# A change to a kernel

A Trainium2 kernel in Tile. Each change is traced through the code before it is run; then its result is given, and at the end why.

## The inputs

From the reference program:

~~~python
D_MODEL = 1024
BATCH = 1
SEQ = 1024
DEPTH = 1
N_MIXERS = 2
D_FF = 4 * D_MODEL
EPS = 1e-6
GLA_HEADS = 4
GLA_DK = D_MODEL // 2
GLA_DV = D_MODEL
GLA_HEAD_K = GLA_DK // GLA_HEADS
GLA_HEAD_V = GLA_DV // GLA_HEADS
GLA_GATE_RANK = 16
GLA_GATE_NORM = 16.0
GLA_CHUNK = 64
GLA_IN = 2 * GLA_DK + 2 * GLA_DV + GLA_GATE_RANK
FOX_HEADS = 16
FOX_HEAD_DIM = D_MODEL // FOX_HEADS
FOX_BLOCK = 128
FOX_IN = 3 * D_MODEL + FOX_HEADS + D_MODEL
kernel_name = "gla_fox_interleaved_hybrid"
_drawn_inputs = setup_inputs
def setup_inputs(seed: int = 0) -> dict:
    key = jax.random.key(seed)
    ks = jax.random.split(key, 24)
    f32 = jnp.float32
    nrm = lambda k, shape, fan_in: jax.random.normal(k, shape, f32) * (fan_in ** -0.5)
    gain = lambda k, n: 1.0 + 0.05 * jax.random.normal(k, (n,), f32)
    return {
        "x": jax.random.normal(ks[0], (BATCH, SEQ, D_MODEL), f32),
        "l0_norm_mix": gain(ks[1], D_MODEL),
        "l0_w_in": nrm(ks[2], (D_MODEL, GLA_IN), D_MODEL),
        "l0_w_gk_up": nrm(ks[3], (GLA_GATE_RANK, GLA_DK), GLA_GATE_RANK),
        "l0_b_gk": 0.1 * jax.random.normal(ks[4], (GLA_DK,), f32),
        "l0_g_onorm": gain(ks[5], GLA_HEAD_V),
        "l0_w_out": nrm(ks[6], (GLA_DV, D_MODEL), GLA_DV),
        "l0_norm_ffn": gain(ks[7], D_MODEL),
        "l0_w_ff1": nrm(ks[8], (D_MODEL, D_FF), D_MODEL),
        "l0_w_ff2": nrm(ks[9], (D_FF, D_MODEL), D_FF),
        "l1_norm_mix": gain(ks[10], D_MODEL),
        "l1_w_in": nrm(ks[11], (D_MODEL, FOX_IN), D_MODEL),
        "l1_b_f": jax.random.uniform(ks[12], (FOX_HEADS,), f32, 1.0, 5.0),
        "l1_g_q": gain(ks[13], FOX_HEAD_DIM),
        "l1_g_k": gain(ks[14], FOX_HEAD_DIM),
        "l1_w_out": nrm(ks[15], (D_MODEL, D_MODEL), D_MODEL),
        "l1_norm_ffn": gain(ks[16], D_MODEL),
        "l1_w_ff1": nrm(ks[17], (D_MODEL, D_FF), D_MODEL),
        "l1_w_ff2": nrm(ks[18], (D_FF, D_MODEL), D_FF),
        "final_norm": gain(ks[19], D_MODEL),
    }
def setup_inputs(seed=0):
    import zlib
    import numpy as np
    out = dict(_drawn_inputs(seed))
    spreads = {}
    factors = {}
    for name, (base, spread) in spreads.items():
        noise = np.random.default_rng([zlib.crc32(name.encode()), seed]).standard_normal(out[name].shape)
        drawn = base * np.exp(spread * noise) if base else spread * noise
        out[name] = __import__('jax').numpy.asarray(drawn.astype(out[name].dtype))
    for name, factor in factors.items():
        out[name] = (out[name] * factor).astype(out[name].dtype)
    return out
~~~

## The kernel

This version passes the check below.

~~~python
from contextlib import ExitStack
import concourse.bass as bass
import concourse.tile as tile
from concourse import mybir
from concourse._compat import with_exitstack
from concourse.masks import make_identity
F32 = mybir.dt.float32
F32R = mybir.dt.float32r
BF16 = mybir.dt.bfloat16
U16 = mybir.dt.uint16
I32 = mybir.dt.int32
AF = mybir.ActivationFunctionType
ALU = mybir.AluOpType
P = 128
T = 1024
D = 1024
KT = D // P
TT = T // P
H = 4
DV = 256
FF = 4096
NF = FF // P
EPS = 1e-6
GN = 1.0 / 16.0
QS = 128.0 ** -0.5
MID = 63
LEVELS = (64, 32, 16, 8, 4, 2, 1)
RANGE = 960.0
def order_after(tc, inst, other, wait=True):
    kind = mybir.DependencyClass.Sync if wait else mybir.DependencyClass.NoSync
    tc.add_manual_dep(inst.ins, other.ins.name, mybir.DependencyInfo(kind, mybir.DependencyReason.DATA),
                      reason="order of phases")
@with_exitstack
def hybrid_trunk(ctx: ExitStack, tc: tile.TileContext, x, xT, w_head, w_r, w_gk, w_up,
                 w_out, w_ff1, w_ff2, vecs, g_fin, out):
    nc = tc.nc
    act, dve, pe, pool = nc.scalar, nc.vector, nc.tensor, nc.gpsimd
    sb = ctx.enter_context(tc.tile_pool(name="sb", bufs=1))
    ps = ctx.enter_context(tc.tile_pool(name="ps", bufs=1, space=bass.MemoryType.PSUM))
    BUFS = dict(big=4, raw=2, w8=3, v8=2, qk=5, og=8, L=2, t4=3, at=1, t2=1, c4=2,
                S=1, Shl=1, on=2, wup=1, st=8, mm=3, gl=5)
    SHAPE = dict(big=[P, 8, 512], raw=[P, 1024], w8=[P, 2, 1024], v8=[P, 2, 1024], qk=[P, 1024],
                 og=[P, 1024], L=[P, 2, 512], t4=[P, 2, 512], at=[P, 512], t2=[P, 2, 512],
                 c4=[P, 1024], S=[P, DV], Shl=[P, 2, DV], on=[P, DV], wup=[P, 512], st=[P, 8],
                 mm=[P, 512], gl=[P, 512])
    count = [0]
    def new(tag, dtype=F32):
        count[0] += 1
        pool_ = ps if tag in ("mm", "gl") else sb
        return pool_.tile(SHAPE[tag], dtype, tag=tag, bufs=BUFS[tag], name=f"{tag}{count[0]}")
    def f32(ap):
        return ap.bitcast(F32)
    def flat(ap):
        return ap.rearrange("p a b -> p (a b)")
    def mm(o, w, m, start, stop):
        pe.matmul(o, w, m, start=start, stop=stop)
    def mm3(o, whi, wlo, mhi, mlo, start, stop):
        mm(o, whi, mhi, start, False)
        mm(o, whi, mlo, False, False)
        mm(o, wlo, mhi, False, stop)
    def split(hi, lo, src):
        act.activation(hi, src, AF.Copy)
        dve.tensor_tensor(lo, src, f32(hi), op=ALU.subtract)
    vec = sb.tile([P, 30], F32, name="vec")
    nc.scalar.dma_start(vec[:, 0:22], vecs)
    act.preload_act_table_set("natural_log_exp_and_others")
    ones = sb.tile([P, P], F32, name="ones")
    dve.memset(ones, 1.0)
    g_mix, b_gk, g_on, g_ffn = vec[:, 0:8], vec[:, 8:12], vec[:, 12:14], vec[:, 14:22]
    one, eps, nb_gk = vec[:, 22:23], vec[:, 23:24], vec[:, 24:28]
    pool.memset(one, 1.0)
    pool.memset(eps, EPS)
    pool.tensor_scalar(nb_gk, b_gk, -1.0, None, op0=ALU.mult)
    ident = sb.tile([P, P], F32, name="ident")
    make_identity(nc, ident)
    cmask = sb.tile([P, 1, P], F32, name="cmask")
    pool.memset(cmask, 1.0)
    pool.affine_select(cmask[:, 0, :], cmask[:, 0, :], [[1, P]], ALU.is_ge, 0.0, base=0, channel_multiplier=-1)
    top = sb.tile([P, 8 * H], F32, name="top")
    def rstd_of(y, ss, n, cnt):
        m, t = new("st")[:, 0:n], new("st")[:, 0:n]
        act.activation(y, ss, AF.Ln, scale=1.0 / cnt, bias=eps)
        act.activation(y, y, AF.Exp, scale=-0.5)
        dve.tensor_scalar(m, ss, -0.5 / cnt, -0.5 * EPS, op0=ALU.mult, op1=ALU.add)
        if n == 1:
            dve.scalar_tensor_tensor(t, y, y, m, op0=ALU.mult, op1=ALU.mult)
        else:
            dve.tensor_tensor(t, y, y, op=ALU.mult)
            dve.tensor_tensor(t, t, m, op=ALU.mult)
        dve.scalar_tensor_tensor(y, t, 1.5, y, op0=ALU.add, op1=ALU.mult)
    def bc(ap, shape):
        return ap.to_broadcast(shape)
    dma = {}
    def unit(src, tag="w8"):
        raw = new("raw")
        hl = [new(tag, F32R), new(tag, F32R)] if tag == "c4" else new(tag, F32R)
        hi, lo = hl if tag == "c4" else (hl[:, 0, :], hl[:, 1, :])
        with tc.high_priority():
            dma["unit"] = nc.sync.dma_start(raw, src)
            split(hi, lo, raw)
        return hi, lo
    def run(general):
        stat = {n: sb.tile([P, w], F32, tag=n, bufs=1, name=f"{n}{int(general)}")
                for n, w in dict(ss1=8, rstd1=8, ss2=8, rstd2=8, rstd3=8).items()}
        ss1, rstd1, ss2, rstd2, rstd3 = (stat[n] for n in ("ss1", "rstd1", "ss2", "rstd2", "rstd3"))
        xs = [[new("big", F32R) for hl in range(2)] for hf in range(2)]
        def X(hf, hl, kt):
            return xs[hf][hl][:, kt, :]
        def xtok(t, hl, kt):
            return xs[t // 4][hl][:, kt, (t % 4) * P:(t % 4) * P + P]
        xraw = {}
        def scaled_x(kt, hf, raw):
            r, g = raw[:, hf * 512:(hf + 1) * 512], g_mix[:, kt:kt + 1]
            dve.tensor_scalar(X(hf, 0, kt), r, g, None, op0=ALU.mult)
            dve.scalar_tensor_tensor(X(hf, 1, kt), r, g, f32(X(hf, 0, kt)), op0=ALU.mult, op1=ALU.subtract)
        def load_x(kt):
            raw = new("og")
            order_after(tc, nc.sync.dma_start(raw, xT[kt * P:(kt + 1) * P, :]), dma["unit"], wait=False)
            for hf in range(2):
                scaled_x(kt, hf, raw)
        def first():
            xr, wr = new("og"), new("raw")
            w = new("w8", F32R)
            hi, lo = w[:, 0, :], w[:, 1, :]
            with tc.high_priority():
                nc.sync.dma_start(xr[:, 0:512], xT[0:P, 0:512])
                nc.sync.dma_start(wr[:, 0:512], w_head[0, 0][:, 0:512])
                nc.sync.dma_start(xr[:, 512:], xT[0:P, 512:])
                dma["unit"] = nc.sync.dma_start(wr[:, 512:], w_head[0, 0][:, 512:])
                for cs in (slice(0, 256), slice(256, 512)):
                    split(hi[:, cs], lo[:, cs], wr[:, cs])
                scaled_x(0, 0, xr)
                scaled_x(0, 1, xr)
                split(hi[:, 512:], lo[:, 512:], wr[:, 512:])
            return hi, lo
        pq = [new("mm") for _ in range(2)]
        pk = [new("mm"), new("gl")]
        pv = [new("gl") for _ in range(4)]
        rbc = new("c4")
        def qk_part(kt, w, hf, passes=(0, 1, 2)):
            for o, c0 in ((pq, 0), (pk, P)):
                for n in passes:
                    mm(o[hf], w[n // 2][:, c0:c0 + P], X(hf, n % 2, kt), kt == 0 and n == 0, kt == KT - 1 and n == 2)
        def v_part(kt, w, hf, passes=(0, 1, 2)):
            for t in range(4 * hf, 4 * hf + 4):
                o = pv[t // 2][:, (t % 2) * DV:(t % 2) * DV + DV]
                for n in passes:
                    mm(o, xtok(t, n % 2, kt), w[n // 2][:, 256:512],
                       kt == 0 and t % 2 == 0 and n == 0, kt == KT - 1 and t % 2 == 1 and n == 2)
        def token_rms():
            for t in range(TT):
                xr = new("og")
                nc.sync.dma_start(xr, x[t * P:(t + 1) * P, :])
                act.activation(xr, xr, AF.Square, accum_out=ss1[:, t:t + 1])
            rstd_of(rstd1, ss1, 8, D)
        def spread_rms():
            dg = new("t2")
            for hf in range(2):
                pb = new("gl")
                for c in range(4):
                    cs = slice(c * P, c * P + P)
                    dve.tensor_scalar(dg[:, hf, cs], ident, rstd1[:, hf * 4 + c:hf * 4 + c + 1], None, op0=ALU.mult)
                    mm(pb[:, cs], ones, dg[:, hf, cs], True, True)
                act.activation(rbc[:, hf * 512:(hf + 1) * 512], pb, AF.Copy)
        if not general:
            warm = new("gl")
            for _ in range(8):
                mm(warm[:, 0:P], ones, ones, True, True)
        for kt in range(KT):
            if kt == 0:
                u = first()
            else:
                if kt % 2 == 0:
                    u = unit(w_head[0, kt // 2])
                load_x(kt)
            w = [u[hl][:, (kt % 2) * 512:(kt % 2) * 512 + 512] for hl in range(2)]
            if kt == 0:
                for hf in range(2):
                    for n in (0, 2, 1):
                        qk_part(kt, w, hf, (n,))
                        v_part(kt, w, hf, (n,))
            elif kt == KT - 1:
                token_rms()
                v_part(kt, w, 0)
                v_part(kt, w, 1)
                qk_part(kt, w, 0)
            else:
                qk_part(kt, w, 0)
                v_part(kt, w, 0)
                qk_part(kt, w, 1)
                v_part(kt, w, 1)
        def half(hf):
            return slice(hf * 512, hf * 512 + 512)
        def evac_q(dst, hf, p_, scale):
            if scale is None:
                dve.tensor_tensor(dst[:, half(hf)], p_, rbc[:, half(hf)], op=ALU.mult)
            else:
                dve.scalar_tensor_tensor(dst[:, half(hf)], p_, scale, rbc[:, half(hf)], op0=ALU.mult, op1=ALU.mult)
        def new_v(h, hf):
            if h == 1 or h == 3 and hf == 1:
                return [new("og", F32R), new("og", F32R)]
            t = new("v8", F32R)
            return [t[:, 0, :], t[:, 1, :]]
        def evac_v(v8, t, p_):
            c = t % 4
            dst = [w[:, c * DV:(c + 1) * DV] for w in v8]
            act.activation(dst[0], p_, AF.Copy, scale=rstd1[:, t:t + 1])
            dve.scalar_tensor_tensor(dst[1], p_, rstd1[:, t:t + 1], f32(dst[0]), op0=ALU.mult, op1=ALU.subtract)
        q, k, A, v, og = {}, {}, {}, {}, {}
        for hf in range(2):
            v[0, hf] = new_v(0, hf)
            for t in range(4 * hf, 4 * hf + 4):
                evac_v(v[0, hf], t, pv[t // 2][:, (t % 2) * DV:(t % 2) * DV + DV])
        spread_rms()
        qk_part(KT - 1, w, 1)
        q[0], k[0] = new("qk"), new("qk")
        for hf in range(2):
            evac_q(q[0], hf, pq[hf], QS)
            evac_q(k[0], hf, pk[hf], None)
        wgr = new("og")
        nc.sync.dma_start(wgr[:, 0:128], w_gk)
        wgs = new("og", F32R)
        wgr3 = wgr[:, 0:128].rearrange("p (k r) -> p k r", r=16)
        wgs5 = wgs.rearrange("p (k g b r) -> p k g b r", k=8, g=4, b=2)
        for g in range(4):
            split(wgs5[:, :, g, 0, :], wgs5[:, :, g, 1, :], wgr3)
        wur = new("og")
        for g in range(8):
            nc.sync.dma_start(wur[g * 16:(g + 1) * 16, 0:512], w_up)
        wus = new("wup", F32R)
        act.activation(wus, wur[:, 0:512], AF.Copy)
        for r0 in (32, 96):
            rs = slice(r0, r0 + 32)
            dve.tensor_tensor(wus[rs, :], wur[rs, 0:512], f32(wus[rs, :]), op=ALU.subtract)
        gk = new("c4", F32R)
        for hf in range(2):
            pg = new("gl")
            for kt in range(KT):
                for hl in range(2):
                    mm(pg, wgs[:, kt * P:(kt + 1) * P], X(hf, hl, kt), kt == 0 and hl == 0, kt == KT - 1 and hl == 1)
            tg = new("t2")[:, 0, :]
            dve.tensor_tensor(tg, pg, rbc[:, half(hf)], op=ALU.mult)
            act.activation(gk[:, half(hf)], tg, AF.Copy)
            dve.tensor_tensor(gk[64:128, half(hf)], tg[64:128, :], f32(gk[64:128, half(hf)]), op=ALU.subtract)
        ops = {}
        state = {}
        def gate(h, hf):
            if hf == 0:
                A[h] = new("qk")
            zp = new("gl")
            mm(zp, wus[:, h * P:(h + 1) * P], gk[:, half(hf)], True, True)
            lr = new("t2")
            l, r = lr[:, 0, :], lr[:, 1, :]
            act.activation(l, zp, AF.Abs, bias=b_gk[:, h:h + 1])
            act.activation(l, l, AF.Exp, scale=-1.0)
            act.activation(l, l, AF.Ln, bias=one)
            act.activation(r, zp, AF.Relu, scale=-1.0, bias=nb_gk[:, h:h + 1])
            dve.tensor_tensor(r, r, l, op=ALU.add)
            ah = A[h][:, half(hf)]
            for c in range(4):
                cs = slice(c * P, c * P + P)
                dve.tensor_tensor_scan(ah[:, cs], ones, r[:, cs], 0.0, op0=ALU.mult, op1=ALU.add)
        def chunks(ap):
            return ap.rearrange("p (c t) -> p c t", t=P)
        def prep_fast(h, hf):
            a = chunks(A[h][:, half(hf)])
            L = new("L")
            lq, lk = L[:, 0, :], L[:, 1, :]
            dve.tensor_tensor(chunks(lq), a, bc(a[:, :, MID:MID + 1], [P, 4, P]), op=ALU.subtract)
            act.activation(lk, lq, AF.Exp, scale=GN)
            act.activation(lq, lq, AF.Exp, scale=-GN)
            e = state[h, hf] = new("st")
            e3 = e.rearrange("p (b c) -> p b c", b=2)
            act.activation(e3[:, 0, :].unsqueeze(2), a[:, :, MID:MID + 1], AF.Exp, scale=-GN)
            pool.tensor_copy(e3[:, 1, :].unsqueeze(2), chunks(lq)[:, :, P - 1:P])
            pool.tensor_copy(top[:, 8 * h + 4 * hf:8 * h + 4 * hf + 4].unsqueeze(2), a[:, :, P - 1:P])
            dve.tensor_tensor(lq, lq, q[h][:, half(hf)], op=ALU.mult)
            dve.tensor_tensor(lk, lk, k[h][:, half(hf)], op=ALU.mult)
            ops[h, hf] = lq, lk
        def scores_fast(h, hf):
            lq, lk = ops[h, hf]
            dp = new("gl")
            for c in range(4):
                cs = slice(c * P, c * P + P)
                mm(dp[:, cs], lk[:, cs], lq[:, cs], True, True)
            at = new("at")
            dve.tensor_tensor(chunks(at), chunks(dp), bc(cmask, [P, 4, P]), op=ALU.mult)
            finish_prep(h, hf, at, lq, lk)
        def finish_prep(h, hf, at, lq, lk):
            ah, qb, kd = (new("t4", F32R) for _ in range(3))
            split(ah[:, 0, :], ah[:, 1, :], at)
            split(qb[:, 0, :], qb[:, 1, :], lq)
            kp = new("gl")
            for c in range(4):
                cs = slice(c * P, c * P + P)
                pe.transpose(kp[:, cs], lk[:, cs], ident)
            split(kd[:, 0, :], kd[:, 1, :], kp)
            ops[h, hf] = ah, qb, kd
        def prep_general(h, hf):
            a = A[h][:, half(hf)]
            qh, kh = q[h][:, half(hf)], k[h][:, half(hf)]
            at = new("at")
            pool.memset(at, 0.0)
            dp = new("gl")
            for c in range(4):
                cs = slice(c * P, c * P + P)
                mm(dp[:, cs], kh[:, cs], qh[:, cs], True, True)
            dve.copy_predicated(chunks(at), bc(ident.bitcast(I32).unsqueeze(1), [P, 4, P]), chunks(dp))
            for s in LEVELS:
                nb = 64 // s
                L = new("L")
                lq, lk = L[:, 0, :], L[:, 1, :]
                a3 = a.rearrange("p (n t) -> p n t", t=2 * s)
                d3 = lq.rearrange("p (n t) -> p n t", t=2 * s)
                q3 = qh.rearrange("p (n t) -> p n t", t=2 * s)
                dve.tensor_tensor(d3, a3, bc(a3[:, :, s - 1:s], [P, 4 * nb, 2 * s]), op=ALU.subtract)
                act.activation(d3[:, :, s:], d3[:, :, s:], AF.Exp, scale=-GN)
                act.activation(d3[:, :, :s], d3[:, :, :s], AF.Exp, scale=GN)
                dve.tensor_tensor(lk, lq, kh, op=ALU.mult)
                dve.tensor_tensor(d3[:, :, s:], d3[:, :, s:], q3[:, :, s:], op=ALU.mult)
                lp = new("gl")
                for c in range(4):
                    mm(lp[:, c * 64:(c + 1) * 64], lk[:, c * P:(c + 1) * P], d3[:, c * nb:(c + 1) * nb, s:], True, True)
                a4 = at.rearrange("p (c n t) -> p c n t", c=4, t=2 * s)[:, :, :, s:]
                m4 = bc(level_mask[s].bitcast(U16).rearrange("p o (n t) -> p o n t", t=s), [P, 4, nb, s])
                dve.copy_predicated(a4, m4, lp[:, 0:256].rearrange("p (c n t) -> p c n t", c=4, t=s))
            L = new("L")
            lq, lk = L[:, 0, :], L[:, 1, :]
            act.activation(lq, a, AF.Exp, scale=-GN)
            e = state[h, hf] = new("st")
            e3 = e.rearrange("p (b c) -> p b c", b=2)
            pool.memset(e3[:, 0, :], 1.0)
            pool.tensor_copy(e3[:, 1, :].unsqueeze(2), chunks(lq)[:, :, P - 1:P])
            dve.tensor_tensor(lq, lq, qh, op=ALU.mult)
            dve.tensor_tensor(chunks(lk), chunks(a), bc(chunks(a)[:, :, P - 1:P], [P, 4, P]), op=ALU.subtract)
            act.activation(lk, lk, AF.Exp, scale=GN)
            dve.tensor_tensor(lk, lk, kh, op=ALU.mult)
            finish_prep(h, hf, at, lq, lk)
        def chunk(h, c):
            hf, cc = c // 4, c % 4
            (ah, qb, kd), v8 = ops[h, hf], v[h, hf]
            ks = slice(cc * P, cc * P + P)
            vs = slice(cc * DV, cc * DV + DV)
            o = new("gl")[:, 0:DV]
            S = state.get((h, "S"))
            if c < TT - 1:
                s_ = new("gl")[:, 0:DV]
                mm3(s_, kd[:, 0, ks], kd[:, 1, ks], v8[0][:, vs], v8[1][:, vs], True, True)
                e = state[h, hf].rearrange("p (b c) -> p b c", b=2)
                if general:
                    g_here, g_next = e[:, 1, cc:cc + 1], None
                else:
                    en = state[h, (c + 1) // 4].rearrange("p (b c) -> p b c", b=2)
                    g_here, g_next = state.get((h, "g")), new("st")[:, 0:1]
                    pool.tensor_tensor(g_next, e[:, 1, cc:cc + 1], en[:, 0, (c + 1) % 4:(c + 1) % 4 + 1], op=ALU.mult)
                    state[h, "g"] = g_next
                with tc.high_priority():
                    if c == 0:
                        state[h, "Z"] = new("S")
                        dve.tensor_copy(state[h, "Z"], s_)
                    else:
                        dve.scalar_tensor_tensor(state[h, "Z"], state[h, "Z"], g_here, s_, op0=ALU.mult, op1=ALU.add)
                    Sn = state[h, "S"] = new("Shl", F32R)
                    Z = state[h, "Z"]
                    if general:
                        split(Sn[:, 0, :], Sn[:, 1, :], Z)
                    else:
                        act.activation(Sn[:, 0, :], Z, AF.Copy, scale=g_next)
                        dve.scalar_tensor_tensor(Sn[:, 1, :], Z, g_next, f32(Sn[:, 0, :]),
                                                 op0=ALU.mult, op1=ALU.subtract)
            mm3(o, ah[:, 0, ks], ah[:, 1, ks], v8[0][:, vs], v8[1][:, vs], True, c == 0)
            if c > 0:
                mm3(o, qb[:, 0, ks], qb[:, 1, ks], S[:, 0, :], S[:, 1, :], False, True)
            if c == 0:
                og[2 * h], og[2 * h + 1] = (new("og" if h < 3 else "qk") for _ in range(2))
            ss = new("st")
            on = ops["on", c % 2] = new("on")
            with tc.high_priority():
                act.activation(on, o, AF.Square, accum_out=ss[:, 0:1])
                rstd_of(ss[:, 1:2], ss[:, 0:1], 1, DV)
                act.activation(on, o, AF.Copy, scale=ss[:, 1:2])
        def chunk_out(h, c):
            on = ops["on", c % 2]
            tp = new("gl")
            for j in range(2):
                pe.transpose(tp[:, j * P:(j + 1) * P], on[:, j * P:(j + 1) * P], ident)
            for j in range(2):
                act.activation(og[2 * h + j][:, c * P:(c + 1) * P], tp[:, j * P:(j + 1) * P], AF.Copy,
                               scale=g_on[:, j:j + 1])
        def proj(box, u, hf, part):
            if part == 0:
                box["p"] = new("mm")
            for kt in range(4 * part, 4 * part + 4):
                ws = slice(kt * P, (kt + 1) * P)
                mm3(box["p"], u[0][:, ws], u[1][:, ws], X(hf, 0, kt), X(hf, 1, kt), kt == 0, kt == KT - 1)
            return box["p"]
        def q_steps(h):
            box = {}
            def go(which, hf, part):
                if hf == 0 and part == 0:
                    box["u"] = unit(w_head[h, which])
                    (q, k)[which][h] = new("qk")
                p_ = proj(box, box["u"], hf, part)
                if part == 1:
                    evac_q((q, k)[which][h], hf, p_, (QS, None)[which])
            return [lambda w=w, hf=hf, part=part: go(w, hf, part)
                    for w in range(2) for hf in range(2) for part in range(2)]
        def v_steps(h):
            box = {}
            def go(t):
                if t == 0:
                    box["u"] = [unit(w_head[h, 2]), unit(w_head[h, 3])]
                if t % 4 == 0:
                    v[h, t // 4] = new_v(h, t // 4)
                p_ = new("mm")
                for kt in range(KT):
                    u = box["u"][kt // 4]
                    ws = slice((kt % 4) * DV, (kt % 4 + 1) * DV)
                    mm3(p_[:, 0:DV], xtok(t, 0, kt), xtok(t, 1, kt), u[0][:, ws], u[1][:, ws], kt == 0, kt == KT - 1)
                with tc.high_priority():
                    evac_v(v[h, t // 4], t, p_[:, 0:DV])
            return [lambda t=t: go(t) for t in range(TT)]
        def r_steps(h):
            box = {}
            def go(j, hf, part):
                if hf == 0 and part == 0:
                    box[j] = unit(w_r[2 * h + j])
                p_ = proj(box, box[j], hf, part)
                if part == 1:
                    re = new("t2")
                    rr, e = re[:, 0, :], re[:, 1, :]
                    dve.tensor_tensor(rr, p_, rbc[:, half(hf)], op=ALU.mult)
                    act.activation(e, rr, AF.Exp, scale=-1.0)
                    act.activation(e, e, AF.Ln, bias=one)
                    act.activation(e, e, AF.Exp, scale=-1.0)
                    dve.tensor_tensor(rr, rr, e, op=ALU.mult)
                    o = og[2 * h + j][:, half(hf)]
                    return dve.tensor_tensor(o, o, rr, op=ALU.mult)
            return [lambda j=j, hf=hf, part=part: go(j, hf, part)
                    for hf in range(2) for j in range(2) for part in range(2)]
        fill = (q_steps(1) + v_steps(1) + q_steps(2) + v_steps(2) + q_steps(3) + r_steps(0) + v_steps(3)
                + r_steps(1) + r_steps(2))
        if general:
            for f in fill[:8]:
                f()
            for h in range(H):
                gate(h, 0)
                gate(h, 1)
                for c in range(TT):
                    if c % 4 == 0:
                        prep_general(h, c // 4)
                    chunk(h, c)
                    chunk_out(h, c)
                for f in fill[8 + 16 * h:24 + 16 * h]:
                    f()
        else:
            def g(f, *args):
                return lambda: f(*args)
            def both_preps(h):
                prep_fast(h, 0)
                prep_fast(h, 1)
            def head_steps(h):
                last = h == H - 1
                return [
                    [g(chunk, h, 0)] + ([g(chunk_out, h - 1, 7)] if h else []),
                    [g(chunk, h, 1), g(chunk_out, h, 0)],
                    [g(chunk, h, 2), g(chunk_out, h, 1)],
                    [g(chunk, h, 3), g(chunk_out, h, 2)],
                    [g(scores_fast, h, 1), g(chunk_out, h, 3)],
                    [] if last else [g(gate, h + 1, 0), g(gate, h + 1, 1)],
                    [g(chunk, h, 4)],
                    [g(chunk, h, 5), g(chunk_out, h, 4)] + ([] if last else [g(both_preps, h + 1)]),
                    [g(chunk, h, 6), g(chunk_out, h, 5)],
                    [g(chunk, h, 7), g(chunk_out, h, 6)],
                    [g(chunk_out, h, 7)] if last else [g(scores_fast, h + 1, 0)],
                    [],
                ]
            for f in fill[:1]:
                f()
            gate(0, 0)
            gate(0, 1)
            both_preps(0)
            for f in fill[1:6]:
                f()
            scores_fast(0, 0)
            for f in fill[6:8]:
                f()
            rest = fill[8:]
            todo = [st for h in range(H) for st in head_steps(h)]
            done = 0
            for n, st in enumerate(todo):
                upto = len(rest) * (n + 1) // len(todo)
                for f in st[:1] + rest[done:done + 1] + st[1:] + rest[done + 1:upto]:
                    f()
                done = upto
        last = [f() for f in r_steps(3)][3]
        if not general:
            over = new("st")
            dve.tensor_reduce(over[:, 0:1], top, axis=mybir.AxisListType.X, op=ALU.max)
            dve.tensor_scalar(over[:, 1:2], over[:, 0:1], RANGE, None, op0=ALU.is_gt)
            pf = new("gl")
            mm(pf[:, 0:1], ones, over[:, 1:2], True, True)
            dve.tensor_copy(flag, pf[:, 0:1])
        ogs = [[new("big", F32R) for hl in range(2)] for hf in range(2)]
        for hf in range(2):
            for i in range(8):
                split(ogs[hf][0][:, i, :], ogs[hf][1][:, i, :], og[i][:, half(hf)])
        x1 = {}
        wtags = ["w8", "w8", "w8", "v8", "v8"]
        wn = [0]
        def unit2(src):
            wn[0] += 1
            return unit(src, wtags[(wn[0] - 1) % 5])
        def wo(dh, tags):
            return [unit(w_out[dh * 4 + i], t) for i, t in enumerate(tags)]
        def out_proj(hf, dh, units, tiles):
            for c in tiles:
                t = hf * 4 + c
                if t not in x1:
                    x1[t] = new("qk") if t < 5 else flat(new("L" if t < 7 else "t4"))
                    order_after(tc, nc.sync.dma_start(x1[t], x[t * P:(t + 1) * P, :]), last)
                p_ = new("mm")
                ks = slice(c * P, c * P + P)
                for kt in range(KT):
                    u = units[kt // 2]
                    ws = slice((kt % 2) * 512, (kt % 2) * 512 + 512)
                    mm3(p_, ogs[hf][0][:, kt, ks], ogs[hf][1][:, kt, ks], u[0][:, ws], u[1][:, ws],
                        kt == 0, kt == KT - 1)
                xd = x1[t][:, half(dh)]
                dve.tensor_tensor(xd, p_, xd, op=ALU.add)
        x1t = {}
        def X1(hf, hl, kt):
            if hf == 0:
                return x1t[0, hl, kt // 2][:, half(kt % 2)]
            return x1t[1, hl][:, kt, :]
        def normed(hf):
            xn = []
            for c in range(4):
                t = hf * 4 + c
                xt = flat(new("t4")) if c < 2 else new("c4")
                act.activation(xt, x1[t], AF.Square, accum_out=ss2[:, t:t + 1])
                rstd_of(rstd2[:, t:t + 1], ss2[:, t:t + 1], 1, D)
                dve.tensor_scalar(xt, x1[t], rstd2[:, t:t + 1], None, op0=ALU.mult)
                xn.append(xt)
            return xn
        def transposed(hf, xn, kts):
            for kt in kts:
                if hf == 0 and kt % 2 == 0:
                    x1t[0, 0, kt // 2], x1t[0, 1, kt // 2] = new("og", F32R), new("og", F32R)
                elif hf == 1 and kt == 0:
                    x1t[1, 0], x1t[1, 1] = new("big", F32R), new("big", F32R)
                p_ = new("gl")
                for c in range(4):
                    pe.transpose(p_[:, c * P:(c + 1) * P], xn[c][:, kt * P:(kt + 1) * P], ident)
                hi, lo = X1(hf, 0, kt), X1(hf, 1, kt)
                act.activation(hi, p_, AF.Copy, scale=g_ffn[:, kt:kt + 1])
                dve.scalar_tensor_tensor(lo, p_, g_ffn[:, kt:kt + 1], f32(hi), op0=ALU.mult, op1=ALU.subtract)
        w0 = wo(0, ("w8", "w8", "w8", "c4"))
        out_proj(0, 0, w0, range(4))
        w1 = wo(1, ("v8", "v8", "w8", "w8"))
        out_proj(0, 1, w1, range(4))
        xn = normed(0)
        out_proj(1, 1, w1, (0, 1))
        transposed(0, xn, range(0, 4))
        out_proj(1, 1, w1, (2,))
        transposed(0, xn, range(4, 8))
        out_proj(1, 1, w1, (3,))
        w0 = wo(0, ("w8", "c4", "v8", "v8"))
        out_proj(1, 0, w0, range(4))
        xn = normed(1)
        NB = NF // 2
        def up(t, c0, c1, a, u2):
            ks = slice((t % 4) * P, (t % 4) * P + P)
            p_ = new("mm" if c0 else "gl")[:, 0:c1 - c0]
            for f in range(2):
                mm3(p_, a[:, f, 0, t // 4, ks], a[:, f, 1, t // 4, ks],
                    u2[f][0][:, c0:c1], u2[f][1][:, c0:c1], f == 0, f == 1)
            xd = x1[t][:, c0:c1]
            dve.tensor_tensor(xd, p_, xd, op=ALU.add)
            return xd
        for b in range(NB):
            u1 = [unit2(w_ff1[2 * b + f]) for f in range(2)]
            a = new("big", F32R).rearrange("p (f l h) t -> p f l h t", f=2, l=2)
            for hf in range(2):
                rs = new("t2" if hf == 0 else "t4")
                for f in range(2):
                    p_ = new("mm" if f else "gl")
                    for kt in range(KT):
                        ws = slice(kt * P, (kt + 1) * P)
                        mm3(p_, u1[f][0][:, ws], u1[f][1][:, ws], X1(hf, 0, kt), X1(hf, 1, kt), kt == 0, kt == KT - 1)
                        if b == 0 and hf == 0 and f == 1:
                            transposed(1, xn, (kt,))
                    r = rs[:, f, :]
                    act.activation(r, p_, AF.Relu)
                    dve.tensor_tensor(r, r, r, op=ALU.mult)
                    split(a[:, f, 0, hf, :], a[:, f, 1, hf, :], r)
            u2 = [unit2(w_ff2[2 * b + f]) for f in range(2)]
            if b < NB - 1:
                for t in range(TT):
                    up(t, 0, 512, a, u2)
                    up(t, 512, 1024, a, u2)
        gfin = new("c4")
        nc.sync.dma_start(gfin, g_fin)
        row = {}
        def cut(t):
            return (0, 512, 768, 1024) if t == TT - 1 else (0, 512, 1024)
        def piece(t, n):
            c0, c1 = cut(t)[n:n + 2]
            xd = up(t, c0, c1, a, u2)
            if n == 0:
                row[t] = new("og"), new("st")
            y, sq = row[t]
            act.activation(y[:, c0:c1], xd, AF.Square, accum_out=sq[:, n:n + 1])
            if t < TT - 1:
                share(t, n, pool)
            if c1 < D:
                pool.tensor_tensor(xd, xd, gfin[:, c0:c1], op=ALU.mult)
        def share(t, n, eng):
            sq = row[t][1]
            ss, z, mz = sq[:, n:n + 1], sq[:, 3:4], sq[:, 4:5]
            if n == len(cut(t)) - 2:
                eng.tensor_scalar(sq[:, 5:6], ss, -0.5 / D, mz, op0=ALU.mult, op1=ALU.add)
            else:
                eng.tensor_scalar(z, ss, 1.0 / D, z if n else EPS, op0=ALU.mult, op1=ALU.add)
                eng.tensor_scalar(mz, z, -0.5, None, op0=ALU.mult)
        def root(t):
            sq, n = row[t][1], len(cut(t)) - 2
            act.activation(sq[:, 6:7], sq[:, n:n + 1], AF.Ln, scale=1.0 / D, bias=sq[:, 3:4])
            act.activation(sq[:, 6:7], sq[:, 6:7], AF.Exp, scale=-0.5)
        def newton(t):
            sq = row[t][1]
            m, yr, tt = sq[:, 5:6], sq[:, 6:7], sq[:, 7:8]
            dve.scalar_tensor_tensor(tt, yr, yr, m, op0=ALU.mult, op1=ALU.mult)
            dve.scalar_tensor_tensor(rstd3[:, t:t + 1], tt, 1.5, yr, op0=ALU.add, op1=ALU.mult)
        def store(t, dh):
            y, xt, rstd = row[t][0], x1[t], rstd3[:, t:t + 1]
            def scaled(c0, c1):
                return y[:, c0:c1], xt[:, c0:c1], rstd
            if t == TT - 1:
                o, i, r = scaled(dh * 512, dh * 512 + 256)
                act.activation(o, i, AF.Copy, scale=r)
                o, i, r = scaled(dh * 512 + 256, dh * 512 + 512)
                if dh == 0:
                    dve.tensor_scalar(o, i, r, None, op0=ALU.mult)
            else:
                o, i, r = scaled(dh * 512, dh * 512 + 512)
                if dh == 0:
                    act.activation(o, i, AF.Copy, scale=r)
            if dh == 1:
                c0 = cut(t)[-2]
                dve.scalar_tensor_tensor(o, i, r, gfin[:, c0:], op0=ALU.mult, op1=ALU.mult)
            nc.sync.dma_start(out[t * P:(t + 1) * P, half(dh)], y[:, half(dh)])
        with tc.manual_schedule(engines={mybir.EngineType.DVE, mybir.EngineType.Activation, mybir.EngineType.Pool}):
            piece(0, 0)
            for t in range(1, TT):
                if t > 1:
                    store(t - 2, 0)
                piece(t - 1, 1)
                if t > 1:
                    store(t - 2, 1)
                root(t - 1)
                piece(t, 0)
                newton(t - 1)
            piece(TT - 1, 1)
            share(TT - 1, 0, dve)
            piece(TT - 1, 2)
            share(TT - 1, 1, dve)
            store(TT - 2, 1)
            share(TT - 1, 2, dve)
            root(TT - 1)
            store(TT - 2, 0)
            newton(TT - 1)
            store(TT - 1, 0)
            store(TT - 1, 1)
    flag = sb.tile([P, 1], I32, name="flag")
    with tc.manual_schedule(engines={mybir.EngineType.PE}):
        run(False)
    go_general = nc.values_load(flag[0:1, 0:1], min_val=0, max_val=P)
    with tc.If(go_general > 0):
        level_mask = {}
        masks = new("on").bitcast(BF16)
        pool.memset(masks, 1.0)
        for n, s in enumerate(LEVELS):
            nb = 64 // s
            m = masks[:, n * 64:(n + 1) * 64].unsqueeze(1)
            mv = m.rearrange("p o (b t) -> p (o b) t", t=s)
            pool.affine_select(mv, mv, [[-2 * s, nb], [0, s]], ALU.is_ge, 0.0, base=0, channel_multiplier=1)
            pool.affine_select(mv, mv, [[2 * s, nb], [0, s]], ALU.is_ge, 0.0, base=s - 1, channel_multiplier=-1)
            level_mask[s] = m
        run(True)
def lay_out(inputs):
    import numpy as np
    def f(name):
        return np.asarray(inputs[name])
    x = f("x").reshape(T, D)
    w_in = f("l0_w_in")
    wq, wk, wv, wr, wg = (w_in[:, a:b] for a, b in ((0, 512), (512, 1024), (1024, 2048), (2048, 3072), (3072, 3088)))
    def stat(w):
        return w.reshape(KT, P, -1).transpose(1, 0, 2)
    w_head = np.empty((H, 4, P, 1024), np.float32)
    h0 = np.concatenate([wq[:, :P], wk[:, :P], wv[:, :DV]], axis=1)
    w_head[0] = h0.reshape(4, 2, P, 512).transpose(0, 2, 1, 3).reshape(4, P, 1024)
    for h in range(1, H):
        w_head[h, 0] = stat(wq[:, h * P:(h + 1) * P]).reshape(P, 1024)
        w_head[h, 1] = stat(wk[:, h * P:(h + 1) * P]).reshape(P, 1024)
        w_head[h, 2:] = wv[:, h * DV:(h + 1) * DV].reshape(2, 4, P, DV).transpose(0, 2, 1, 3).reshape(2, P, 1024)
    w_r = wr.reshape(KT, P, 8, P).transpose(2, 1, 0, 3).reshape(8, P, 1024)
    w_out = f("l0_w_out").reshape(4, 2, P, 2, 512).transpose(3, 0, 2, 1, 4).reshape(8, P, 1024)
    w_ff1 = f("l0_w_ff1").reshape(KT, P, NF, P).transpose(2, 1, 0, 3).reshape(NF, P, 1024)
    w_ff2 = f("l0_w_ff2").reshape(NF, P, 1024)
    vecs = np.concatenate([f("l0_norm_mix").reshape(8, P).T, f("l0_b_gk").reshape(4, P).T,
                           f("l0_g_onorm").reshape(2, P).T, f("l0_norm_ffn").reshape(8, P).T], axis=1)
    arrays = dict(
        x=x, xT=x.T, w_head=w_head, w_r=w_r, w_gk=stat(wg).reshape(P, 128), w_up=f("l0_w_gk_up"),
        w_out=w_out, w_ff1=w_ff1, w_ff2=w_ff2, vecs=vecs,
        g_fin=np.broadcast_to(f("final_norm").reshape(1, D), (P, D)),
    )
    return {n: np.ascontiguousarray(a) for n, a in arrays.items()}
def kernel(**inputs):
    import concourse.bacc as bacc
    from concourse.bass_utils import run_bass_kernel_spmd
    arrays = lay_out(inputs)
    nc = bacc.Bacc("TRN2", target_bir_lowering=False, num_devices=1)
    args = {n: nc.dram_tensor(f"in_{n}", a.shape, mybir.dt.from_np(a.dtype), kind="ExternalInput").ap()
            for n, a in arrays.items()}
    args["out"] = nc.dram_tensor("out_y", (T, D), F32, kind="ExternalOutput").ap()
    with tile.TileContext(nc) as tc:
        hybrid_trunk(tc, **args)
    r = run_bass_kernel_spmd(nc, [{f"in_{n}": a for n, a in arrays.items()}], core_ids=[0])
    return r.results[0]["out_y"].reshape(1, T, D)
~~~

## The check

Each version is built for the chip and then run in the instruction-level simulator with its race detector on. The run must end, and the outputs must be finite and agree with the reference within bounds. A version can fail by a data race, a semaphore race, a deadlock, NaN or inf, wrong values, a read of memory that it has not written, or a refusal by the build. The simulator fills memory that was never written with NaN and refuses most reads of bytes that still belong to an earlier tile. Tile gives a tile its slot at its first write; tiles of one tag take their slots in the order in which the code first writes them, while other ready work may be reordered; a deadlock over slots is found when the kernel is built.

## Change 1, to the kernel above

~~~diff
--- before.py
+++ after.py
@@ -38,7 +38,7 @@
     sb = ctx.enter_context(tc.tile_pool(name="sb", bufs=1))
     ps = ctx.enter_context(tc.tile_pool(name="ps", bufs=1, space=bass.MemoryType.PSUM))
     BUFS = dict(big=4, raw=2, w8=3, v8=2, qk=5, og=8, L=2, t4=3, at=1, t2=1, c4=2,
-                S=1, Shl=1, on=2, wup=1, st=8, mm=3, gl=5)
+                S=1, Shl=1, on=2, wup=1, st=8, mm=2, gl=6)
     SHAPE = dict(big=[P, 8, 512], raw=[P, 1024], w8=[P, 2, 1024], v8=[P, 2, 1024], qk=[P, 1024],
                  og=[P, 1024], L=[P, 2, 512], t4=[P, 2, 512], at=[P, 512], t2=[P, 2, 512],
                  c4=[P, 1024], S=[P, DV], Shl=[P, 2, DV], on=[P, DV], wup=[P, 512], st=[P, 8],
@@ -506,11 +506,6 @@
             for i in range(8):
                 split(ogs[hf][0][:, i, :], ogs[hf][1][:, i, :], og[i][:, half(hf)])
         x1 = {}
-        wtags = ["w8", "w8", "w8", "v8", "v8"]
-        wn = [0]
-        def unit2(src):
-            wn[0] += 1
-            return unit(src, wtags[(wn[0] - 1) % 5])
         def wo(dh, tags):
             return [unit(w_out[dh * 4 + i], t) for i, t in enumerate(tags)]
         def out_proj(hf, dh, units, tiles):
@@ -578,27 +573,101 @@
             xd = x1[t][:, c0:c1]
             dve.tensor_tensor(xd, p_, xd, op=ALU.add)
             return xd
-        for b in range(NB):
-            u1 = [unit2(w_ff1[2 * b + f]) for f in range(2)]
-            a = new("big", F32R).rearrange("p (f l h) t -> p f l h t", f=2, l=2)
+        def hidden(b, hf, u1, emit):
+            rs = new("t2")
+            for f in range(2):
+                p_ = new("mm")
+                for kt in range(KT):
+                    ws = slice(kt * P, (kt + 1) * P)
+                    mm3(p_, u1[f][0][:, ws], u1[f][1][:, ws], X1(hf, 0, kt), X1(hf, 1, kt), kt == 0, kt == KT - 1)
+                    if b == 0 and hf == 0 and f == 1:
+                        transposed(1, xn, (kt,))
+                r = rs[:, f, :]
+                act.activation(r, p_, AF.Relu)
+                act.activation(r, r, AF.Square)
+                emit(f, r)
+            return rs
+        def unit1(b):
+            return [unit(w_ff1[2 * b + f]) for f in range(2)]
+        def parts2(b):
+            r0, r1 = new("raw"), new("raw")
+            v, v_, w, c = new("v8", F32R), new("v8", F32R), new("w8", F32R), new("c4", F32R)
+            ap = dict(zip(("B11", "T1", "B21", "T2", "B22", "T3", "T4"),
+                          (v[:, 0, :], v[:, 1, :], v_[:, 0, :], v_[:, 1, :], w[:, 0, :], w[:, 1, :], c)))
+            Bm = {n: (t[:, 0:512], t[:, 512:1024]) for n, t in ap.items()}
+            B11, B12, B21, B22 = r0[:, 0:512], r0[:, 512:1024], r1[:, 0:512], r1[:, 512:1024]
+            T1, T2, T3, T4 = (f32(Bm[n][1]) for n in ("T1", "T2", "T3", "T4"))
+            nc.sync.dma_start(r0, w_ff2[2 * b])
+            nc.sync.dma_start(r1, w_ff2[2 * b + 1])
+            pool.tensor_tensor(Bm["T1"][1], B12, B11, op=ALU.subtract)
+            split(*Bm["B11"], B11)
+            pool.tensor_tensor(Bm["T2"][1], B22, T1, op=ALU.subtract)
+            split(*Bm["T1"], T1)
+            split(*Bm["B21"], B21)
+            pool.tensor_tensor(Bm["T4"][1], B21, T2, op=ALU.subtract)
+            split(*Bm["T2"], T2)
+            split(*Bm["B22"], B22)
+            pool.tensor_tensor(Bm["T3"][1], B22, B12, op=ALU.subtract)
+            split(*Bm["T3"], T3)
+            split(*Bm["T4"], T4)
+            return Bm
+        def parts1(rs):
+            ab = flat(new("big", F32R)).rearrange("p (i l m t) -> p i l m t", l=2, m=2, t=P)
+            Am = {n: (ab[:, i, 0], ab[:, i, 1]) for i, n in enumerate(("A11", "S1", "A12", "S2", "S4", "S3", "A22"))}
+            r = rs.rearrange("p f (m e t) -> p f m e t", m=2, e=2)
+            A11, A21, A12, A22 = r[:, 0, :, 0, :], r[:, 0, :, 1, :], r[:, 1, :, 0, :], r[:, 1, :, 1, :]
+            S1, S2, S3, S4 = (f32(Am[n][1]) for n in ("S1", "S2", "S3", "S4"))
+            pool.tensor_tensor(Am["S1"][1], A21, A22, op=ALU.add)
+            pool.tensor_tensor(Am["S2"][1], S1, A11, op=ALU.subtract)
+            pool.tensor_tensor(Am["S3"][1], A11, A21, op=ALU.subtract)
+            pool.tensor_tensor(Am["S4"][1], A12, S2, op=ALU.subtract)
+            for n, src in (("A11", A11), ("S1", S1), ("A12", A12), ("S2", S2), ("S4", S4), ("S3", S3), ("A22", A22)):
+                split(*Am[n], src)
+            return Am
+        def blocks(hf, Am, Bm):
+            bank = {}
+            def mul(n, i, j, start):
+                for m in range(2):
+                    if start:
+                        bank[n, m] = new("gl")
+                    mm3(bank[n, m], Am[i][0][:, m, :], Am[i][1][:, m, :], Bm[j][0], Bm[j][1], start, True)
+            def add(n, e, dh):
+                for m in range(2):
+                    xd = x1[4 * hf + 2 * m + e][:, half(dh)]
+                    dve.tensor_tensor(xd, bank[n, m], xd, op=ALU.add)
+            def add_pool(n, e, dh):
+                tmp = new("t4")
+                for m in range(2):
+                    xd = x1[4 * hf + 2 * m + e][:, half(dh)]
+                    act.activation(tmp[:, m, :], bank[n, m], AF.Copy)
+                    pool.tensor_tensor(xd, tmp[:, m, :], xd, op=ALU.add)
+            mul("U", "A11", "B11", True)
+            add_pool("U", 0, 0)
+            mul("V", "S1", "T1", True)
+            add_pool("V", 1, 1)
+            mul("W", "A12", "B21", True)
+            add("W", 0, 0)
+            mul("U", "S2", "T2", False)
+            add("U", 0, 1)
+            mul("V", "S4", "B22", False)
+            add("V", 0, 1)
+            mul("U", "S3", "T3", False)
+            add("U", 1, 1)
+            mul("U", "A22", "T4", False)
+            add("U", 1, 0)
+        for b in range(NB - 1):
+            u1 = unit1(b)
+            Am = []
             for hf in range(2):
-                rs = new("t2" if hf == 0 else "t4")
-                for f in range(2):
-                    p_ = new("mm" if f else "gl")
-                    for kt in range(KT):
-                        ws = slice(kt * P, (kt + 1) * P)
-                        mm3(p_, u1[f][0][:, ws], u1[f][1][:, ws], X1(hf, 0, kt), X1(hf, 1, kt), kt == 0, kt == KT - 1)
-                        if b == 0 and hf == 0 and f == 1:
-                            transposed(1, xn, (kt,))
-                    r = rs[:, f, :]
-                    act.activation(r, p_, AF.Relu)
-                    dve.tensor_tensor(r, r, r, op=ALU.mult)
-                    split(a[:, f, 0, hf, :], a[:, f, 1, hf, :], r)
-            u2 = [unit2(w_ff2[2 * b + f]) for f in range(2)]
-            if b < NB - 1:
-                for t in range(TT):
-                    up(t, 0, 512, a, u2)
-                    up(t, 512, 1024, a, u2)
+                Am.append(parts1(hidden(b, hf, u1, lambda f, r: None)))
+            Bm = parts2(b)
+            for hf in range(2):
+                blocks(hf, Am[hf], Bm)
+        u1 = unit1(NB - 1)
+        a = new("big", F32R).rearrange("p (f l h) t -> p f l h t", f=2, l=2)
+        for hf in range(2):
+            hidden(NB - 1, hf, u1, lambda f, r: split(a[:, f, 0, hf, :], a[:, f, 1, hf, :], r))
+        u2 = [unit(w_ff2[2 * NB - 2 + f], "v8") for f in range(2)]
         gfin = new("c4")
         nc.sync.dma_start(gfin, g_fin)
         row = {}
~~~

### Trace

1. The diff, in order.
 - `BUFS`: `mm` goes from 3 to 2 and `gl` from 5 to 6. Both tags live in PSUM with shape `[P, 512]` F32, one bank each.
 - `wtags`, `wn` and `unit2` are removed. They steered weights over `w8`/`v8`.
 - The old FFN loop is removed. `hidden` (tags `t2`, `mm`), `unit1` (`w8`), `parts2` (`raw` x2, `v8` x2, `w8`, `c4`), `parts1` (`big`) and `blocks` (six `gl` banks U, V, W, plus `t4` staging) are added.
 - The loop now runs `NB - 1` trips in this form. The last trip builds the old `a` and a `u2` in `v8` for the unchanged tail.

2. PSUM space. The new total is 2 + 6 = 8 banks of 2 KiB, and the old total was 3 + 5 = 8. Each partition has 8 banks, so the pool fits. Space closes; the next matter is whether every phase can live with two `mm` banks.

3. Who uses `mm`, and how many are live at once? The opening phase is not in any hunk: `pq = [new("mm") for _ in range(2)]`, `pk = [new("mm"), new("gl")]`, `pv = [new("gl") for _ in range(4)]`. That names three `mm` tiles, pq[0], pq[1] and pk[0], and five `gl` tiles, pk[1] and pv[0..3]. Hunk 1 ends near the `SHAPE` lines and hunk 2 starts at line 506, so these lines stand as they are. The constant 3 in the passing code equals this count of three.

4. Can the third `mm` tile wait for one of the first two? A slot is taken at the first write, so the first trip is run by hand. At kt = 0 the code runs `for hf in range(2): for n in (0, 2, 1): qk_part(kt, w, hf, (n,)); v_part(kt, w, hf, (n,))`.
 - hf = 0, n = 0: `for o, c0 in ((pq, 0), (pk, P))` writes `pq[0]` (mm slot 1 of 2), then `pk[0]` (mm slot 2 of 2). `v_part` then writes pv[0] and pv[1] in `gl`.
 - hf = 0, n = 2 and n = 1: the same tiles again.
 - hf = 1, n = 0: `mm(o[hf], ...)` with o = pq first writes `pq[1]`, the third `mm` tile. No `mm` slot was ever released.

5. When is `pq[0]` or `pk[0]` released? Both are accumulated over all kt, with `stop` only at `kt == KT - 1 and n == 2`. A middle trip, kt = 3, calls `qk_part(kt, w, 0)` and writes both again. At kt = 7 `qk_part(kt, w, 0)` writes them once more. Their readers are `evac_q(q[0], hf, pq[hf], QS)` and `evac_q(k[0], hf, pk[hf], None)`, which come after `spread_rms()` and `qk_part(KT - 1, w, 1)`. The release of either slot therefore needs the kt = 7 matmuls and the evacuation by `dve`.

6. Could TensorE run those later matmuls before the first write of `pq[1]`? The run is traced under `with tc.manual_schedule(engines={mybir.EngineType.PE}): run(False)`, which keeps PE in code order. The first write of `pq[1]` at kt = 0 precedes every kt = 1 to 7 matmul on `pq[0]`. The cycle is: `pq[1]` kt = 0 waits for a slot; the slot waits for the evacuation of `pq[0]` or `pk[0]`; that evacuation waits for PE's kt = 7 work; PE's kt = 7 work stands behind `pq[1]` kt = 0. Even with free PE order, `spread_rms` writes `rbc`, which the evacuation needs, through a new `gl` tile, but that is secondary. The cycle does not depend on data or timing.

7. Does the sixth `gl` bank help? Tags do not share slots: each tile is taken with `tag=tag, bufs=BUFS[tag]`. pk[1] and pv[0..3] take five of six, the sixth stays spare (the `warm` tile is done by then), and pq[1] cannot use it because its tag is `mm`. Step 6 stands.

8. The remaining places, briefly. Is the seven-product algebra right? U = A11·B11 goes to (0,0), and W = A12·B21 is added to (0,0), giving C11. U + S2·T2 goes to (0,1), and V = S1·T1 plus S4·B22 is added there, giving C12. U + S3·T3 goes to (1,1) beside the earlier V, giving C22. U + A22·T4 with `T4 = B21 - T2` goes to (1,0), giving C21. All four match the two-by-two product with S1 = A21 + A22, S2 = S1 - A11, S3 = A11 - A21, S4 = A12 - S2.

9. Is token indexing right? `r = rs.rearrange("p f (m e t) -> p f m e t", m=2, e=2)` puts token tile 2m + e at (m, e), and the adds use `x1[4 * hf + 2 * m + e]`. They agree. `ab` splits 4096 columns into i = 8 groups of 512, of which seven are named, so it stays inside the tile.

10. Does resuming accumulation after a read keep the partial sum? `mul("U", "S2", "T2", False)` issues no start. The Trainium skill's PSUM page says that engine reads leave the written bits alone and that a start matmul clears only its own bank. Each of U, V, W per m has its own bank, so the sum continues, and hardware allows a synchronised mid-group read.

11. Are the in-place differences read before they are split? T2 is formed from T1 before `split(*Bm["T1"], T1)`, and T4 from T2 before `split(*Bm["T2"], T2)`. S2 to S4 are formed before the split loop. GpSimd touches only SBUF: `add_pool` first copies the bank to `tmp` with `act`. These close.

12. Do the new FFN slots circulate? blocks holds six `gl` banks; W is freed after `add("W", 0, 0)` and V after its second add, so the next hf can take its U there. `big` needs x1t[1,0], x1t[1,1] and two Am tiles, four of four. `w8` holds u1's two plus one from `parts2`, three of three. `hidden` needs at most two `mm`. No second cycle shows here.

13. Weighing: the FFN rewrite traces clean in the places checked, but the bank moved from `mm` to `gl` starves the opening projections, which keep three `mm` accumulators alive across all eight kt trips. This is met first, at the first write of `pq[1]`, and is certain on every schedule. The forecast is a deadlock over `mm` slots, found when the kernel is built.

Verdict before the run: it deadlocks (chance of passing: 3 in 100).

### Result

The version deadlocked.

~~~text
DeadlockException: Deadlock detected!
Tile mm6_91 (needed by I-143, InstMatmult from kernel.py::56) is waiting for a slot of tag 'mm' of pool 'ps' (bufs=2); all of that tag's slots are held by mm5_90, mm7_92.
Tile w828_382 (needed by I-384, InstActivation from kernel.py::62) is waiting for a slot of tag 'w8' of pool 'sb' (bufs=3); all of that tag's slots are held by w817_110, w820_204, w824_293.
Tile raw71_717 (needed by I-719, InstDMACopy from kernel.py::99) is waiting for a slot of tag 'raw' of pool 'sb' (bufs=2); all of that tag's slots are held by raw27_381, raw57_614.
If the tiles on a line above must be live at the same time, raise bufs= for their tag or give some of them another tag.
  line 796, in kernel: with tile.TileContext(nc) as tc:
~~~

## Trying a fix

Steps 3 to 6 found it: the message's mm6_91 is `pq[1]`, and the holders mm5_90 and mm7_92 are `pq[0]` and `pk[0]`, with bufs=2. A repair must keep six `gl` banks for `blocks`, so `pk[0]` should move to the spare sixth.

~~~diff
--- before.py
+++ after.py
@@ -135,5 +135,5 @@
             return hi, lo
         pq = [new("mm") for _ in range(2)]
-        pk = [new("mm"), new("gl")]
+        pk = [new("gl") for _ in range(2)]
         pv = [new("gl") for _ in range(4)]
         rbc = new("c4")
~~~

The opening now holds two `mm` and six `gl` accumulators, eight banks in all. `warm` makes a seventh `gl` tile, but its matmuls precede the others and nothing reads it. `spread_rms` needs a bank once all six are held, and the `evac_v` calls before it free those of `pv`. Later phases drain each `mm` tile promptly. The remaining risk is the untested rewrite, chiefly the precision of differences written into F32R tiles before splitting. Chance of passing: 83 in 100.

The patched version stopped with an error in the simulator.

~~~text
RuntimeError: I-4523: start=False matmul into gl676_4487 outside an open accumulation group in that PSUM bank (none started, already stopped, or the data belongs to another group): missing start=True?
~~~

### A second try, on top of the first

The run shows the first fault gone: the version builds, and a fault hidden behind it appears. The message says that I-4523 accumulates into gl676_4487 with no open group. The likely place is `blocks`: `mul` ends `mm3(..., start, True)`, so U is stopped after A11·B11, then S2·T2 enters with start False. V with S4·B22 and U with S3·T3 and A22·T4 repeat the slip; step 10 weighed only the written bits, not the stop. The repair tried here lets no product resume a closed group. Holding groups open would make engines read unfinished ones, which no printed line does. Closing each product and adding it to every destination, A11·B11 to four blocks, S2·T2 to three, V and S3·T3 to two, keeps the seven products.

~~~diff
--- before.py
+++ after.py
@@ -644,15 +644,22 @@
             mul("U", "A11", "B11", True)
             add_pool("U", 0, 0)
+            add("U", 0, 1)
+            add("U", 1, 1)
+            add("U", 1, 0)
             mul("V", "S1", "T1", True)
             add_pool("V", 1, 1)
+            add("V", 0, 1)
             mul("W", "A12", "B21", True)
             add("W", 0, 0)
-            mul("U", "S2", "T2", False)
+            mul("U", "S2", "T2", True)
             add("U", 0, 1)
-            mul("V", "S4", "B22", False)
+            add("U", 1, 1)
+            add("U", 1, 0)
+            mul("V", "S4", "B22", True)
             add("V", 0, 1)
-            mul("U", "S3", "T3", False)
+            mul("U", "S3", "T3", True)
             add("U", 1, 1)
-            mul("U", "A22", "T4", False)
+            add("U", 1, 0)
+            mul("U", "A22", "T4", True)
             add("U", 1, 0)
         for b in range(NB - 1):
~~~

Every product now starts and stops its own group in a fresh `gl` bank, so no matmul resumes a closed one. The four blocks receive the same terms as in step 8, summed in F32 in `x1`. Banks circulate, since each pair is freed by adds that stand before later products. The price is fourteen adds per m instead of seven. The remaining risk is precision, chiefly of differences rounded on writing into F32R tiles, and a build refusal further on. Chance of passing: 77 in 100.

The patched version passed the check.

The run confirms both edits together: six `gl` and two `mm` banks hold the opening accumulators, and products closed one by one stay within the bounds; it was not run on a chip. The patch cures the faults for the check and keeps the seven products. It gives up the running sums in U and V, with seven more adds per m. Passing `stop` as True only for each bank's last product is another place to try, not run; whether the simulator accepts the reads of a group still open is not shown. The first try's "must keep six `gl` banks" is too strong: with five, W's second bank could take the one that the add of W's first bank frees, so putting back `mm=3` and `gl=5` is another place to mend the deadlock, not run.

## Why change 1 failed

By Tile's slot rule, given in the check's text, a tile takes a slot of its own tag at its first write; `mm=3` protected the opening before. The simulator's message gives the second rule, as it holds for this kernel's matmuls: here a start=False matmul needs an open group in its bank. The old `up` started at f == 0, stopped at f == 1 and was read only afterwards. By the Trainium skill's PSUM page, a stop changes nothing on the chip, so the second edit answers a rule of the check: on written bits that are still set, the resumed sums would have gone on adding.

On a chip. The build stops while the instructions are being ordered, so no program exists and nothing reaches a chip.

The trace in hindsight. Steps 3 to 6 decided the deadlock and hold. Step 7 is borne out in that a sixth `gl` bank could not help while `pk[0]` and `pq[1]` both kept the tag `mm`; the first try put that bank to use. The first result did not test steps 8 to 12, because ordering stopped in the opening phase. Step 10 closed the resumed accumulation on the chip's written bits and its mid-group read, and did not ask whether the check accepts a group resumed after its stop; the second run refused it. The first patched version was built without a deadlock, which bears out step 12. The last version's pass agrees with steps 8 and 9, though the sums of step 8 are now formed in `x1`.

To carry over. When slots, here PSUM banks, are moved from one tag to another, count the tiles of the shrunken tag that are live together in every phase, the untouched ones included, in first-write order, above all where PE is held to code order and the accumulators stay open across a whole loop. Where a bank is to be resumed, check its `start` and `stop` marks as well as its written bits.
